# A change to a kernel

A Trainium2 kernel in Tile for eight cores. Each change is traced through the code before it is run; then its result is given, and at the end why.

## The inputs

From the reference program:

~~~python
D_MODEL = 1024
BATCH = 1
SEQ = 2048
DEPTH = 1
PLE_DIM = 256
MIX_WIDTH = D_MODEL
GDN_WIDTH = MIX_WIDTH // 2
HGRN_WIDTH = MIX_WIDTH - GDN_WIDTH
HEAD_DIM = 128
GDN_HEADS = GDN_WIDTH // HEAD_DIM
HGRN_HEADS = HGRN_WIDTH // HEAD_DIM
CONV_WIDTH = 4
GDN_CHUNK = 64
HGRN_CHUNK = 16
D_FF = 4 * D_MODEL
EPS = 1e-6
OFF_GDN_QKV = 0
OFF_GDN_Z = OFF_GDN_QKV + 3 * GDN_WIDTH
OFF_GDN_A = OFF_GDN_Z + GDN_WIDTH
OFF_GDN_B = OFF_GDN_A + GDN_HEADS
OFF_HG_F = OFF_GDN_B + GDN_HEADS
OFF_HG_I = OFF_HG_F + HGRN_WIDTH
OFF_HG_Q = OFF_HG_I + HGRN_WIDTH
OFF_HG_G = OFF_HG_Q + HGRN_WIDTH
IN_COLS = OFF_HG_G + HGRN_WIDTH
kernel_name = 'hymba_gdn_hgrn2_sandwich_ple'
_drawn_inputs = setup_float32
def setup_float32(seed: int = 0) -> dict:
    key = jax.random.key(0)
    ks = jax.random.split(key, 20)
    f32 = jnp.float32
    nrm = lambda k, shape, scale: scale * jax.random.normal(k, shape, f32)
    gain = lambda k, shape: 1.0 + 0.02 * jax.random.normal(k, shape, f32)
    return {
        'x': jax.random.normal(ks[0], (BATCH, SEQ, D_MODEL), f32),
        'p': jax.random.normal(ks[1], (DEPTH, BATCH, SEQ, PLE_DIM), f32),
        'pre_mix_norm': gain(ks[2], (DEPTH, D_MODEL)),
        'w_in': nrm(ks[3], (DEPTH, D_MODEL, IN_COLS), D_MODEL ** -0.5),
        'gdn_conv': nrm(ks[4], (DEPTH, CONV_WIDTH, 3 * GDN_WIDTH), CONV_WIDTH ** -0.5),
        'gdn_a_log': jnp.log(jax.random.uniform(ks[5], (DEPTH, GDN_HEADS), f32, 1.0, 16.0)),
        'gdn_dt_bias': nrm(ks[6], (DEPTH, GDN_HEADS), 0.1),
        'gdn_norm': gain(ks[7], (DEPTH, HEAD_DIM)),
        'hgrn_lb_logits': nrm(ks[8], (DEPTH, HGRN_WIDTH), 1.0),
        'hgrn_norm': gain(ks[9], (DEPTH, HEAD_DIM)),
        'w_out': nrm(ks[10], (DEPTH, MIX_WIDTH, D_MODEL), MIX_WIDTH ** -0.5),
        'post_mix_norm': gain(ks[11], (DEPTH, D_MODEL)),
        'pre_mlp_norm': gain(ks[12], (DEPTH, D_MODEL)),
        'w_mlp_up': nrm(ks[13], (DEPTH, D_MODEL, D_FF), D_MODEL ** -0.5),
        'w_mlp_down': nrm(ks[14], (DEPTH, D_FF, D_MODEL), D_FF ** -0.5),
        'post_mlp_norm': gain(ks[15], (DEPTH, D_MODEL)),
        'w_ple_proj': nrm(ks[16], (DEPTH, PLE_DIM, D_MODEL), PLE_DIM ** -0.5),
        'ple_norm': gain(ks[17], (DEPTH, D_MODEL)),
        'w_ple_gate': nrm(ks[18], (DEPTH, D_MODEL, D_MODEL), D_MODEL ** -0.5),
    }
def setup_float32(seed=0):
    import zlib
    import numpy as np
    out = dict(_drawn_inputs(seed))
    spreads = {}
    factors = {'gdn_a_log': 4.188,
     'gdn_dt_bias': 8.0,
     'gdn_norm': 21.2,
     'hgrn_norm': 15.867,
     'post_mix_norm': 10.544,
     'pre_mlp_norm': 14.339,
     'post_mlp_norm': 18.501,
     'ple_norm': 36.394}
    for name, (base, spread) in spreads.items():
        noise = np.random.default_rng([zlib.crc32(name.encode()), seed]).standard_normal(out[name].shape)
        drawn = base * np.exp(spread * noise) if base else spread * noise
        out[name] = __import__('jax').numpy.asarray(drawn.astype(out[name].dtype))
    for name, factor in factors.items():
        out[name] = (out[name] * factor).astype(out[name].dtype)
    return out
def setup_inputs():
    return {k: jnp.asarray(v).astype(jnp.bfloat16) for k, v in setup_float32(0).items()}
~~~

## The kernel

This version passes the check below. Parts that the changes do not touch are left out, as marked.

~~~python
import contextlib
import itertools
import numpy as np
import ml_dtypes
import concourse.bass as bass
import concourse.tile as tile
from concourse import mybir
from concourse.libnrt import PhysicalAddress, get_dma_mask_from_physical, logical_to_physical_core_id
from concourse.kernels.custom_comms.mesh import tile_mesh_allgather_device, tile_mesh_alltoall_device
BF = mybir.dt.bfloat16
F32 = mybir.dt.float32
U16 = mybir.dt.uint16
AF = mybir.ActivationFunctionType
OP = mybir.AluOpType
GROUPS = [list(range(8))]
EPS = 1e-6
def input_shard_spec():
    return {"p": (None, None, ("core_a", "core_b", "hbm"), None)}
def _constants():
    i = np.arange(128)
    eye = np.eye(128)
    neg = np.where(i[None, :] < i[:, None], -30000.0, 0.0)
# ... lines 23 to 28 left out
    U = i[:, None] <= i[None, :]
# ... lines 30 to 36 left out
    def __init__(self):
        self.now, self.events, self.tasks = 0.0, {}, []
    def add(self, prio, gen):
        self.tasks.append([prio, self.now, None, gen])
    def run(self, until=None):
        while self.tasks and not (until is not None and until in self.events):
# ... lines 43 to 65 left out
def kernel(tc, ins, outs):
    nc = tc.nc
    mm = nc.tensor.matmul
    V, A, G = nc.vector, nc.scalar, nc.gpsimd
    ins = {k: v.ap() for k, v in ins.items()}
# ... lines 71 to 77 left out
    hm_np = np.concatenate([np.ones((192, 1), np.float32), np.tile(blk, (8, 1))], axis=1)
    hm_np[:24, 0] = 0.0
    hm_d = nc.inline_tensor(hm_np, name="hm")
    FW = 260
    with contextlib.ExitStack() as es:
        cp = es.enter_context(tc.sbuf_pool(name="const", bufs=1))
        NW = 10
# ... lines 85 to 87 left out
        mp = mixes.enter_context(tc.sbuf_pool(name="mix", bufs=1))
        def ps(tag, dt=F32):
            return pp.tile([128, 512] if dt == F32 else [128, 1024], dt, tag=tag, bufs=3 if tag == "pd" else 5, name=tag)
        pid = nc.sync.partition_id()
        x = cp.tile([128, 2, 1024], BF, name="x")
        xh = mp.tile([24, 128], BF, name="xh")
        hm = mp.tile([24, 25], F32, name="hm")
# ... lines 95 to 100 left out
        wab = mp.tile([128, 8, 8], BF, name="wab")
        nc.sync.dma_start(out=wab[:], in_=wi[:, 2048:2056].rearrange("(k p) c -> p k c", p=128))
        ca = cp.tile([128, ca_np.shape[1]], BF, name="ca")
        cb = mp.tile([128, cb_np.shape[1]], BF, name="cb")
        cf = mp.tile([128, 384], F32, name="cf")
        vec = mp.tile([56, 128], BF, name="vec")
        vec2 = mp.tile([10, 128], BF, name="vec2")
        dtb = mp.tile([128, 4], BF, name="dtb")
        alog = mp.tile([128, 4], BF, name="alog")
# ... lines 110 to 124 left out
        def load_weights(*done):
            freed.update(done)
            while len(W) < len(order):
                i = len(W)
                if i >= NW and order[i - NW][0] not in freed:
                    return
                name, src, c0 = order[i]
                shape = [128, 4, 1024] if src is None else [128, 8, 512]
                t = wp.tile(shape, BF, tag="w", name="w_" + name)
                if src is None:
                    nc.sync.dma_start(out=t[:], in_=down[512 * c0:512 * c0 + 512, :].rearrange("(k p) c -> p k c", p=128))
                elif src == "ple":
                    nc.sync.dma_start(out=t[:, 0:4, :].rearrange("p (k a) c -> p k (a c)", k=2),
                                      in_=ins["w_ple_proj"][0].rearrange("(k p) c -> p k c", p=128))
                    nc.sync.dma_start(out=t[:, 4, :].rearrange("p (t c) -> p t c", t=2),
                                      in_=p_in[0, 0].rearrange("(t p) c -> p t c", p=128))
                else:
                    nc.sync.dma_start(out=t[:], in_=src[:, c0:c0 + 512].rearrange("(k p) c -> p k c", p=128))
                W[name] = t
                if name == "k":
                    nc.sync.dma_start(out=cf[:], in_=cf_d[:, :])
                    nc.sync.dma_start(out=cb[:], in_=cb_d[:, :])
                if name == "pl":
                    for n, k in enumerate(("ple_norm", "post_mix_norm", "post_mlp_norm")):
                        nc.sync.dma_start(out=bc[:, n, :], in_=ins[k][0].partition_broadcast(128))
        bc = cp.tile([128, 3, 1024], BF, name="bc")
        load_weights()
        negh = cp.tile([128, 16], F32, name="negh")
# ... lines 153 to 157 left out
        def b4(ap):
            return ap.unsqueeze(1).to_broadcast([128, 4, 128])
        def v4(ap):
            return ap.rearrange("p (h i) -> p h i", h=4)
        def hs(h):
            return slice(h * 128, h * 128 + 128)
        hnT = mp.tile([128, 8, 260], BF, name="hnT")
        junk = cp.tile([128, 512], BF, name="junk")
        xs = mp.tile([128, 2, 1024], BF, tag="sh0", name="xs")
        xhs = mp.tile([24, 128], BF, name="xhs")
        st = mp.tile([128, 12], F32, name="st")
        def sumsq(src, ssq, scr, eps):
            V.tensor_tensor_reduce(out=scr, in0=src, in1=src, scale=1 / 1024.0, scalar=eps, op0=OP.mult, op1=OP.add, accum_out=ssq)
        def rstd_pool(dst, ssq, npart):
            return G.tensor_tensor(out=dst, in0=ssq, in1=negh[:npart, 0:1], op=OP.pow)
        ET = mybir.EngineType
        with tc.manual_schedule(engines={ET.PE, ET.DVE, ET.Activation, ET.Pool}):
            vps = ps("pd", BF)
            vc = cp.tile([128, 56], F32, name="vc")
# ... lines 177 to 183 left out
            def ssq_half(t):
                A.activation(out=xs[:, t, 512:1024], in_=x[:, t, 512:1024], func=AF.Square, scale=1 / 32.0, accum_out=st[:, 2 + t:3 + t])
                sumsq(x[:, t, 0:512], st[:, t:t + 1], xs[:, t, 0:512], EPS)
            def ssq_sum(t):
                V.tensor_tensor(out=st[:, 4 + t:5 + t], in0=st[:, t:t + 1], in1=st[:, 2 + t:3 + t], op=OP.add)
                rstd_pool(st[:, 6 + t:7 + t], st[:, 4 + t:5 + t], 128)
            def scale(t):
                V.tensor_scalar(out=xs[:, t, :], in0=x[:, t, :], scalar1=st[:, 6 + t:7 + t], scalar2=None, op0=OP.mult)
                for k in range(8):
                    nc.tensor.transpose(tvs[t][:, k, :], xs[:, t, hs(k)], ident)
            def evac_a(t):
                for k in range(4):
                    A.activation(out=hnT[:, k, 4 + 128 * t:132 + 128 * t], in_=tvs[t][:, k, :], func=AF.Copy, scale=pmix[:, k:k + 1])
            def evac_v(t):
                return V.tensor_tensor(out=hnT[:, 4:8, 4 + 128 * t:132 + 128 * t], in0=tvs[t][:, 4:8, :],
                                       in1=pmix[:, 4:8].unsqueeze(2).to_broadcast([128, 4, 128]), op=OP.mult)
            ssq_half(0)
            ssq_sum(0)
# ... lines 202 to 216 left out
            V.tensor_tensor(out=hnT[:, :, 1:4], in0=tph[:, 0:24].rearrange("p (r k) -> p k r", r=3),
                            in1=pmix.unsqueeze(2).to_broadcast([128, 8, 3]), op=OP.mult)
            evac_v(1)
            def hn(k, t):
                return hnT[:, k, 4 + 128 * t:132 + 128 * t]
            beta = mp.tile([128, 8], F32, name="beta")
            ax = mp.tile([128, 2, 4], F32, name="ax")
            ab = mp.tile([128, 2, 4], F32, name="ab")
            ae = mp.tile([128, 2, 4], F32, name="ae")
            na = mp.tile([128, 4], F32, name="na")
# ... lines 227 to 230 left out
            abv = abp[:, 0:16].rearrange("p (t c) -> p t c", t=2)
            V.tensor_tensor(out=ax[:], in0=abv[:, :, 0:4], in1=dtb[:].unsqueeze(1).to_broadcast([128, 2, 4]), op=OP.add)
            last_dve = V.tensor_copy(out=ab[:], in_=abv[:, :, 4:8])
            A.activation(out=na[:], in_=alog[:], func=AF.Exp)
# ... lines 235 to 239 left out
        dg = mp.tile([128, 48, 128], BF, tag="sh4", name="dg")
        def diags(c0, c1, on_act=False):
            for ct in range(c0, c1):
                for j in range(4):
                    n = j * 12 + ct
                    if on_act:
                        A.activation(out=dg[:, n, :], in_=ident, func=AF.Copy, scale=vc[:, n:n + 1])
                    else:
                        V.tensor_scalar(out=dg[:, n, :], in0=ident, scalar1=vc[:, n:n + 1], scalar2=None, op0=OP.mult)
        def diags_pool(c0):
            for j in range(4):
                n = j * 12 + c0
                G.tensor_tensor(out=dg[:, n:n + 4, :], in0=ident.unsqueeze(1).to_broadcast([128, 4, 128]),
                                in1=vc[:, n:n + 4].unsqueeze(2).to_broadcast([128, 4, 128]), op=OP.mult)
        with tc.issue_after(last_dve.ins):
            diags(4, 6)
        nrm = cp.tile([128, 2], F32, name="nrm")
        pmlp = cp.tile([128, 8], F32, name="pmlp")
        def late_vectors():
            vps = ps("pc", BF)
            nc.tensor.transpose(vps[:, 0:10], vec2[:], ident[0:10, 0:10])
            V.tensor_copy(out=pmlp[:], in_=vps[:, 0:8])
            V.tensor_scalar(out=nrm[:], in0=vps[:, 8:10], scalar1=0.5, scalar2=None, op0=OP.mult)
        Q = [[], []]
        def new_q(t):
            q = mp.tile([128, 512], BF, tag=f"Q{t}", bufs=4, name="Q")
            G.tensor_copy(out=v4(q[:]), in_=b4(ident))
            Q[t].append(q)
        with tc.issue_after(last_pool.ins):
# ... lines 269 to 272 left out
        beg = mp.tile([128, 8], F32, name="beg")
        bh = mp.tile([128, 8], F32, name="bh")
        ge = mp.tile([128, 24], F32, name="ge")
        etail, cd = ge[:, 8:16], ge[:, 16:24]
        DT = [mp.tile([128, 512], BF, name=f"DT{t}") for t in range(2)]
        DS = [mp.tile([128, 512], BF, name=f"DS{t}") for t in range(2)]
        Er = [mp.tile([128, 512], BF, name=f"Er{t}") for t in range(2)]
        last_lo = {}
        def g_gates():
            g = mp.tile([128, 2, 4], F32, name="g")
            gv = g[:].rearrange("p t h -> p (t h)")
            V.scalar_tensor_tensor(out=ax[:], in0=ax[:], scalar=0.0, in1=ae[:], op0=OP.max, op1=OP.add)
            V.scalar_tensor_tensor(out=g[:], in0=ax[:], scalar=-1.0, in1=na[:].unsqueeze(1).to_broadcast([128, 2, 4]),
                                   op0=OP.mult, op1=OP.mult)
            gh = mp.tile([128, 8], BF, name="gh")
            ghf = mp.tile([128, 16], F32, name="ghf")
# ... lines 289 to 291 left out
            gU = mp.tile([128, 16, 128], BF, tag="sh1", name="gU")
            last_lo[0] = G.tensor_tensor(out=gU[:, 8:16, :], in0=Ub.unsqueeze(1).to_broadcast([128, 8, 128]),
                            in1=ghf[:, 8:16].unsqueeze(2).to_broadcast([128, 8, 128]), op=OP.mult)
            for n in range(8):
                V.tensor_scalar(out=gU[:, n, :], in0=Ub, scalar1=ghf[:, n:n + 1], scalar2=None, op0=OP.mult)
# ... lines 297 to 305 left out
            for t in range(2):
# ... lines 307 to 312 left out
                A.activation(out=DT[t][:], in_=dp[:], func=AF.Exp)
                G.tensor_tensor(out=v4(DS[t][:]), in0=v4(DT[t][:]), in1=b4(nstrict), op=OP.mult)
                yield 800, 0
                ep = ps("pc")
                mm(ep[:], lhsT=ones, rhs=hi, start=True, stop=False)
                mm(ep[:], lhsT=ones, rhs=lo, start=False, stop=True)
                A.activation(out=Er[t][:], in_=ep[:], func=AF.Exp)
                yield 550, 0
            yield 0, 2200
            yield "set", "gates"
        S = {w: mp.tile([128, 4, 256], BF, name=f"sil_{w}") for w in "kqv"}
        cbase = {"k": 4, "q": 0, "v": 8}
        cv, last_sil, last_th = {}, {}, {}
        def conv(w, h, pre):
            if h % 2 == 0:
                cv[0] = ps("pd")
            cvp = cv[0]
            for j in range(4):
                mm(cvp[:, (h % 2) * 256:(h % 2) * 256 + 256], lhsT=dg[:, j * 12 + cbase[w] + h, :],
                   rhs=pre[:, j:j + 256], start=j == 0, stop=j == 3)
            if h % 2 == 1:
                th = mp.tile([128, 512], F32, tag="th", bufs=2, name="th")
                last_th[0] = A.activation(out=th[:], in_=cvp[:], func=AF.Tanh, scale=0.5)
                last_sil[0] = V.scalar_tensor_tensor(out=S[w][:, h - 1:h + 1, :].rearrange("p a b -> p (a b)"),
                                       in0=th[:], scalar=1.0, in1=cvp[:], op0=OP.add, op1=OP.mult)
        def g_dense():
            units = [(w, h) for w in ("k", "f", "hq", "v") for h in range(4)]
            units += [("i", 0), ("i", 1)] + [("q", h) for h in range(4)]
            pend, pr2 = None, {}
            for w, h in units + [(None, 0)]:
                post = None
                if w in ("k", "q", "v"):
                    pr = ps("pd")
                    for k in range(8):
                        mm(pr[:, 0:259], lhsT=W[w][:, k, hs(h)], rhs=hnT[:, k, 1:260], start=k == 0, stop=k == 7)
                    pre = mp.tile([128, 260], BF, tag="pre", bufs=3, name="pre")
                    if w == "k" and h < 2:
                        pre_done = V.tensor_copy(out=pre[:, 0:259], in_=pr[:, 0:259])
                        if h:
                            with tc.issue_after(pre_done.ins):
                                diags(6, 8)
                            with tc.issue_after(last_lo[0].ins):
                                diags_pool(8)
                    else:
                        A.copy(out=pre[:, 0:259], in_=pr[:, 0:259])
                    post = (w, h, pre)
# ... lines 359 to 377 left out
                if w:
                    yield (2100 if w == "i" else 1060), 0
                else:
                    yield 0, 900
                if pend:
# ... lines 383 to 387 left out
        rr = mp.tile([128, 2, 8], F32, name="rr")
        rb = mp.tile([128, 2, 8], BF, name="rb")
        def l2cols(n, s):
            sq = mp.tile([128, 4, 256], BF, tag="sq", bufs=1, name="sq")
            if n:
                A.activation(out=sq[:], in_=s[:], func=AF.Square)
            else:
                V.tensor_tensor(out=sq[:], in0=s[:], in1=s[:], op=OP.mult)
            yield
            sp = ps("pc")
            for t in range(2):
                for h in range(4):
                    mm(sp[:, 4 * t + h:4 * t + h + 1], lhsT=sq[:, h, hs(t)], rhs=ones[:, 0:1], start=True, stop=True)
            if n:
                V.tensor_scalar(out=rr[:, n, :], in0=sp[:, 0:8], scalar1=128 * EPS, scalar2=512 * EPS * EPS, op0=OP.mult, op1=OP.add)
                return
            V.tensor_scalar(out=rr[:, n, :], in0=sp[:, 0:8], scalar1=4 * EPS, scalar2=None, op0=OP.add)
            G.tensor_tensor(out=rr[:, n, :], in0=rr[:, n, :], in1=negh[:, 0:8], op=OP.pow)
        def row_scale(dst, src, n, t):
            bp = ps("pc")
            for h in range(4):
                mm(bp[:, hs(h)], lhsT=rb[:, n, 4 * t + h:4 * t + h + 1].to_broadcast([128, 128]),
                   rhs=ident, start=True, stop=True)
            V.tensor_tensor(out=dst[:, :, hs(t)], in0=src[:, :, hs(t)], in1=v4(bp[:]), op=OP.mult)
        kT, qT, vT = S["k"], S["q"], S["v"]
        kb = mp.tile([128, 4, 256], BF, tag="sh5", name="kb")
        kbg = mp.tile([128, 2, 4, 128], BF, tag="kbg", name="kbg")
        kt = mp.tile([128, 2, 4, 128], BF, tag="kt", name="kt")
        vb = mp.tile([128, 2, 4, 128], BF, tag="vb", name="vb")
        qg = mp.tile([128, 2, 4, 128], BF, name="qg")
        NT, QK, Y = [None, None], [None, None], [None, None]
        def colb(ap, t):
            return ap[:, 4 * t:4 * t + 4].unsqueeze(2).to_broadcast([128, 4, 128])
        def g_k():
            yield "wait", "sil_k"
# ... lines 423 to 429 left out
            for t in range(2):
# ... lines 431 to 436 left out
                n = mp.tile([128, 512], BF, name=f"NT{t}")
# ... lines 438 to 441 left out
        def g_kt():
            yield "wait", "NT1"
            for t in range(2):
                tp = ps("pc", BF)
                tv = tp[:].rearrange("p (a h c) -> p a h c", a=2, h=4)
                for h in range(4):
                    nc.tensor.transpose(tv[:, 0, h, :], kT[:, h, hs(t)], ident)
                V.tensor_tensor(out=kbg[:, t], in0=tv[:, 0], in1=colb(beg, t), op=OP.mult)
                for h in range(4):
                    A.activation(out=kt[:, t, h, :], in_=tv[:, 0, h, :], func=AF.Copy, scale=etail[:, 4 * t + h:4 * t + h + 1])
                yield 260, 800
            yield "set", "kt"
        def g_vt():
            yield "wait", "sil_v"
            yield 0, 1300
            for t in range(2):
                tp = ps("pc", BF)
                tv = tp[:].rearrange("p (a h c) -> p a h c", a=2, h=4)
                for h in range(4):
                    nc.tensor.transpose(tv[:, 1, h, :], vT[:, h, hs(t)], ident)
                V.tensor_tensor(out=vb[:, t], in0=tv[:, 1], in1=colb(bh, t), op=OP.mult)
                yield 260, 800
            yield "wait", "kt"
            yield "set", "kv"
        def q_g(t):
            V.tensor_tensor(out=qg[:, t], in0=qT[:, :, hs(t)], in1=v4(Er[t][:]), op=OP.mult)
        def q_k(t):
            qkp = ps("pc")
            for h in range(4):
                mm(qkp[:, hs(h)], lhsT=kT[:, h, hs(t)], rhs=qT[:, h, hs(t)], start=True, stop=True)
            QK[t] = mp.tile([128, 512], BF, name=f"QK{t}")
            V.tensor_tensor(out=QK[t][:], in0=qkp[:], in1=DT[t][:], op=OP.mult)
        def g_inv(t):
            yield "wait", f"NT{t}"
            yield 0, 1000
            zp = ps("pc", BF)
            for h in range(4):
                nc.tensor.transpose(zp[:, hs(h)], NT[t][:, hs(h)], ident)
            Z = mp.tile([128, 512], BF, tag=f"Z{t}", bufs=2, name="Z")
            A.copy(out=Z[:], in_=zp[:, 0:512])
            V.copy_predicated(out=v4(Q[t][0][:]), mask=b4(masks[0]).bitcast(U16), data=v4(NT[t][:]))
            yield 260, 1000
            for lv in range(6):
                q = Q[t][lv]
# ... lines 486 to 489 left out
                if s < 32:
                    V.copy_predicated(out=v4(Q[t][lv + 1][:]), mask=b4(masks[lv + 1]).bitcast(U16), data=v4(tp[:]))
                else:
                    for c in range(0, 128, 2 * s):
                        A.copy(out=v4(Q[t][lv + 1][:])[c:c + s, :, c + s:c + 2 * s], in_=v4(tp[:])[c:c + s, :, c + s:c + 2 * s])
                zp = ps("pc")
                for h in range(4):
                    mm(zp[:, hs(h)], lhsT=q[:, hs(h)], rhs=Z[:, hs(h)], start=True, stop=True)
                Z = mp.tile([128, 512], BF, tag=f"Z{t}", bufs=2, name="Z")
# ... lines 499 to 501 left out
                yield 520, 900
            yp = ps("pc")
            for h in range(4):
                mm(yp[:, hs(h)], lhsT=Z[:, hs(h)], rhs=Q[t][6][:, hs(h)], start=True, stop=True)
            Y[t] = mp.tile([128, 512], BF, name=f"Y{t}")
            V.tensor_tensor(out=v4(Y[t][:]), in0=v4(yp[:]), in1=b4(ident), op=OP.add)
            yield 260, 900
            yield "set", f"Y{t}"
        uw = mp.tile([128, 2, 4, 256], BF, tag="sh0", name="uw")
        A1 = mp.tile([128, 4, 128], BF, name="A1")
        B1 = mp.tile([128, 4, 128], BF, name="B1")
        A2T = mp.tile([128, 4, 128], BF, name="A2T")
        H = {}
        def get_snd():
            if "snd" not in H:
                H["snd"] = mp.tile([128, 8, FW], BF, tag="f", name="snd")
                G.memset(H["snd"][:, :, 257:FW], 0.0)
            return H["snd"][:].rearrange("p (h e) f -> p h e f", e=2)
        def g_state():
            yield "wait", "kv"
            for t in range(2):
                yield "wait", f"Y{t}"
                for hp in range(2):
# ... lines 525 to 529 left out
                    dst = uw[:, t, 2 * hp:2 * hp + 2, :].rearrange("p a b -> p (a b)")
                    (A.copy if hp else V.tensor_copy)(out=dst, in_=up_[:])
                    yield 260, 0
                yield 0, 800
# ... lines 534 to 556 left out
            for h in range(4):
                mm(btp[:, hs(h)], lhsT=A2T[:, h, :], rhs=B1[:, h, :], start=True, stop=False)
                mm(btp[:, hs(h)], lhsT=kt[:, 1, h, :], rhs=uw[:, 1, h, 0:128], start=False, stop=True)
            A.copy(out=sndv[:, :, 0, 0:128], in_=v4(atp[:]))
            A.copy(out=sndv[:, :, 1, 0:128], in_=v4(atp[:]))
            V.tensor_copy(out=sndv[:, :, :, 128:192], in_=btp[:].rearrange("p (h e c) -> p h e c", h=4, e=2))
            yield 780, 900
            yield "set", "gdn"
        f = mp.tile([128, 4, 256], F32, tag="f", name="f")
        KR = mp.tile([128, 4, 256], BF, name="KR")
        QP = mp.tile([128, 4, 256], BF, name="QP")
        hq = mp.tile([128, 4, 256], BF, tag="hq", name="hq")
        hv = mp.tile([128, 2, 512], BF, name="hv")
        att = [mp.tile([128, 512], BF, name=f"att{t}") for t in range(2)]
        HB1 = mp.tile([128, 4, 128], BF, name="HB1")
        def hproj(w, h, p_):
            c = h % 2
            for k in range(8):
                mm(p_[:, c * 256:(c + 1) * 256], lhsT=W[w][:, k, hs(h)], rhs=hnT[:, k, 4:260], start=k == 0, stop=k == 7)
            if h == 3:
                load_weights(w)
            if c == 0:
                return
            th = mp.tile([128, 512], F32, tag="th", bufs=2, name="th")
            last_th[0] = A.activation(out=th[:], in_=p_[:], func=AF.Tanh, scale=0.5)
            hsl = slice(h - 1, h + 1)
            if w == "f":
                V.tensor_scalar(out=f[:, hsl, :].rearrange("p a b -> p (a b)"), in0=th[:], scalar1=0.5, scalar2=0.5,
                                op0=OP.mult, op1=OP.add)
                V.tensor_scalar(out=KR[:, hsl, :].rearrange("p a b -> p (a b)"), in0=th[:], scalar1=-0.5, scalar2=0.5,
                                op0=OP.mult, op1=OP.add)
            else:
                V.scalar_tensor_tensor(out=hq[:, hsl, :].rearrange("p a b -> p (a b)"), in0=th[:], scalar=1.0, in1=p_[:],
                                       op0=OP.add, op1=OP.mult)
        def g_hgrn():
            yield "wait", "fq"
            yield 0, 1300
            def hlevel(kk, qq, s):
                for t in range(2):
                    lp = ps("pc")
                    for h in range(4):
                        mm(lp[:, hs(h)], lhsT=kk[:, h, hs(t)], rhs=qq[:, h, hs(t)], start=True, stop=True)
                    av, lv_ = v4(att[t][:]), v4(lp[:])
                    if s == 0:
                        V.tensor_tensor(out=av, in0=lv_, in1=b4(ident), op=OP.mult)
                    elif s < 32:
                        V.copy_predicated(out=av, mask=b4(masks[s.bit_length() - 1]).bitcast(U16), data=lv_)
                    else:
                        for c in range(0, 128, 2 * s):
                            A.copy(out=av[c:c + s, :, c + s:c + 2 * s], in_=lv_[c:c + s, :, c + s:c + 2 * s])
            late_vectors()
            hlevel(KR, hq, 0)
            V.tensor_tensor(out=QP[:], in0=hq[:], in1=f[:], op=OP.mult)
            yield 520, 2000
            T = f[:].rearrange("p h n -> p (h n)")
            for lv in range(7):
                s = 1 << lv
                hlevel(KR, QP, s)
                qv = QP[:].rearrange("p h (b e s) -> p (h b) e s", e=2, s=s)
                kv = KR[:].rearrange("p h (b e s) -> p (h b) e s", e=2, s=s)
                Tv = T.rearrange("p (b e) -> p b e", e=2)
                nb = 512 // s
                G.tensor_tensor(out=kv[:, :, 0, :], in0=kv[:, :, 0, :],
                                in1=Tv[:, :, 1:2].to_broadcast([128, nb, s]), op=OP.mult)
                (V if lv >= 3 else G).tensor_tensor(out=qv[:, :, 1, :], in0=qv[:, :, 1, :],
                                in1=Tv[:, :, 0:1].to_broadcast([128, nb, s]), op=OP.mult)
                Tn = mp.tile([128, nb], F32, tag=f"T{lv % 2}", name="Tn")
                V.tensor_tensor(out=Tn[:], in0=Tv[:, :, 0], in1=Tv[:, :, 1], op=OP.mult)
                T = Tn[:]
                yield 520, 2300
                if lv == 0:
                    yield "set", "fdead"
            Th = T.rearrange("p (h t) -> p h t", t=2)
            H["Th"] = Th
            krt = mp.tile([128, 2, 4, 128], BF, tag="hq", name="krt")
            tpk = ps("pc", BF)
# ... lines 633 to 647 left out
            for h in range(4):
                V.scalar_tensor_tensor(out=sndv[:, h, :, 192:256], in0=HB1[:, h, :].rearrange("p (e c) -> p e c", e=2),
                                       scalar=Th[:, h, 1:2], in1=hb2p[:, hs(h)].rearrange("p (e c) -> p e c", e=2),
                                       op0=OP.mult, op1=OP.add)
            V.tensor_tensor(out=sndv[:, :, :, 256:257], in0=Th[:, :, 0:1].unsqueeze(2).to_broadcast([128, 4, 2, 1]),
                            in1=Th[:, :, 1:2].unsqueeze(2).to_broadcast([128, 4, 2, 1]), op=OP.mult)
            yield 520, 1500
            yield "set", "hgrn"
        def g_exchange():
            S0 = mp.tile([128, 8, 128], BF, tag="kbg", name="S0")
            rcv = mp.tile([128, 8, FW], BF, tag="sh1", name="rcv")
            Ss = mp.tile([128, 8, 128], BF, tag="vb", name="Ss")
            late = mp.tile([128, 6144], BF, tag="sh4", name="late")
            gz = late[:, 0:2048].rearrange("p (t c) -> p t c", t=2)
            V.memset(Ss[:, 0, :], 0.0)
            tile_mesh_alltoall_device(tc, rcv[:], H["snd"][:], replica_groups=GROUPS)
            def zg(n, t):
                zp = ps("pd")
                w = "zg"[n]
                for k in range(8):
                    mm(zp[:], lhsT=hn(k, t), rhs=W[w][:, k, :], start=k == 0, stop=k == 7)
                    if k % 2 and k < 7:
                        yield
                th = mp.tile([128, 512], F32, tag="th", bufs=2, name="th")
                A.activation(out=th[:], in_=zp[:], func=AF.Tanh, scale=0.5)
                gates.append(lambda: V.scalar_tensor_tensor(out=gz[:, t, n * 512:(n + 1) * 512], in0=th[:], scalar=1.0,
                                                            in1=zp[:], op0=OP.add, op1=OP.mult))
                yield
            gates = []
            def gate():
                gates.pop(0)()
            PT, PG, RG, RH = [None, None], [None, None], [None, None], [None, None]
            QP2 = late[:, 5632:6144].rearrange("p (h c) -> p h c", h=4)
            P2 = late[:, 3072:3584]
            def pt_(t):
                pp_ = ps("pc")
                for h in range(4):
                    mm(pp_[:, hs(h)], lhsT=uw[:, t, h, 128:256], rhs=QK[t][:, hs(h)], start=True, stop=True)
                PT[t] = late[:, 2048 + 512 * t:2560 + 512 * t]
                V.tensor_tensor(out=PT[t], in0=qg[:, t].rearrange("p h c -> p (h c)"), in1=pp_[:], op=OP.subtract)
            def p2_():
                p2p = ps("pc")
                for h in range(4):
                    mm(p2p[:, hs(h)], lhsT=A1[:, h, :], rhs=PT[1][:, hs(h)], start=True, stop=True)
                A.copy(out=P2, in_=p2p[:])
                PG[0], PG[1] = PT[0], P2
            def rg_(t):
                rg = ps("pc")
                for h in range(4):
                    if t:
                        mm(rg[:, hs(h)], lhsT=PT[1][:, hs(h)], rhs=B1[:, h, :], start=True, stop=False)
                    mm(rg[:, hs(h)], lhsT=QK[t][:, hs(h)], rhs=uw[:, t, h, 0:128], start=t == 0, stop=True)
                RG[t] = late[:, 3584 + 1024 * t:4096 + 1024 * t]
                A.copy(out=RG[t], in_=rg[:])
            def rh_(t):
                rh = ps("pc")
                for h in range(4):
                    if t:
                        mm(rh[:, hs(h)], lhsT=QP[:, h, 128:256], rhs=HB1[:, h, :], start=True, stop=False)
                    mm(rh[:, hs(h)], lhsT=att[t][:, hs(h)], rhs=hv[:, t, hs(h)], start=t == 0, stop=True)
                RH[t] = late[:, 4096 + 1024 * t:4608 + 1024 * t]
                A.copy(out=RH[t], in_=rh[:])
            G.tensor_tensor(out=QP2, in0=QP[:, :, 128:256], in1=H["Th"][:, :, 0:1].to_broadcast([128, 4, 128]), op=OP.mult)
            l2 = l2cols(1, qT)
            z0 = zg(0, 0)
            next(l2)
            next(z0)
            q_g(1)
            q_k(1)
            q_k(0)
            q_g(0)
            for _ in z0:
                pass
            next(l2, None)
            pt_(1)
            pt_(0)
            rg_(0)
            rh_(0)
            rh_(1)
            gate()
            p2_()
            rg_(1)
            fill = itertools.chain(zg(1, 0), zg(0, 1))
            pl = ple()
            next(pl)
            for c in range(7):
                sp = ps("pc")
                mm(sp[:, 0:64], lhsT=rcv[:, c, 0:128], rhs=Ss[:, c, 0:64], start=True, stop=True)
                V.scalar_tensor_tensor(out=Ss[:, c + 1, 64:128], in0=Ss[:, c, 64:128], scalar=rcv[:, c, 256:257],
                                       in1=rcv[:, c, 192:256], op0=OP.mult, op1=OP.add)
                V.tensor_tensor(out=Ss[:, c + 1, 0:64], in0=sp[:, 0:64], in1=rcv[:, c, 128:192], op=OP.add)
                next(fill, None)
            tile_mesh_alltoall_device(tc, S0[:], Ss[:], replica_groups=GROUPS)
            gate()
            for _ in pl:
                pass
            for _ in fill:
                pass
            load_weights("z")
            def rest():
                for _ in zg(1, 1):
                    pass
                load_weights("g")
            return S0, gz, PG, RG, RH, QP2, rest, gates
        mixT = cp.tile([128, 8, 256], BF, name="mixT")
        def heads_mm(t):
            ops, ss = [], mp.tile([128, 24], F32, tag="ss", bufs=2, name="ss")
            for n in range(2):
                op_ = ps("pc")
                mm(op_[:], lhsT=ident, rhs=(RG if n == 0 else RH)[t], start=True, stop=True)
                for h in range(4):
                    if n == 0:
                        l = PG[t][:, hs(h)]
                    else:
                        l = QP2[:, h, :] if t else QP[:, h, 0:128]
                    mm(op_[:, hs(h)], lhsT=l, rhs=S0[:, 2 * h:2 * h + 2, 64 * n:64 * n + 64], start=False, stop=True,
                       skip_group_check=True)
                sq = mp.tile([128, 512], F32, tag=("KR", "sq", "sil_v", "sil_q")[2 * t + n], name="osq")
                if t:
                    for h in range(4):
                        A.activation(out=sq[:, hs(h)], in_=op_[:, hs(h)], func=AF.Square, accum_out=ss[:, 4 * n + h:4 * n + h + 1])
                else:
                    A.activation(out=sq[:], in_=op_[:], func=AF.Square)
                    V.tensor_reduce(out=ss[:, 4 * n:4 * n + 4], in_=v4(sq[:]), axis=mybir.AxisListType.X, op=OP.add)
                heads_rstd(t, n, ss)
                ops.append(op_)
            return ops, ss
        def heads_rstd(t, n, ss):
            c = slice(8 + 4 * n, 12 + 4 * n)
            if n:
                V.tensor_scalar(out=ss[:, c], in0=ss[:, 4:8], scalar1=1 / 128.0, scalar2=EPS, op0=OP.mult, op1=OP.add)
            else:
                V.scalar_tensor_tensor(out=ss[:, c], in0=ss[:, 0:4], scalar=1 / 128.0, in1=rr[:, 1, 4 * t:4 * t + 4],
                                       op0=OP.mult, op1=OP.add)
            G.tensor_tensor(out=ss[:, 16 + 4 * n:20 + 4 * n], in0=ss[:, c], in1=negh[:, 0:4], op=OP.pow)
        def heads_norm(t, ops, ss):
            mx = mp.tile([128, 8, 128], BF, tag="sh5" if t == 0 else "sil_k", name="mx")
            for n in (0, 1):
                V.tensor_tensor(out=mx[:, 4 * n:4 * n + 4, :].rearrange("p h c -> p (h c)"), in0=ops[n][:],
                                in1=gz[:, t, n * 512:(n + 1) * 512], op=OP.mult)
            return mx, ss
        def heads_out(t, mx, ss):
            def scale(h0, h1):
                V.tensor_tensor(out=mx[:, h0:h1], in0=mx[:, h0:h1],
                                in1=ss[:, 16 + h0:16 + h1].unsqueeze(2).to_broadcast([128, h1 - h0, 128]), op=OP.mult)
            scale(0, 4)
            for h in (4, 5):
# ... lines 795 to 797 left out
            for n in range(2):
                for k in range(4):
                    nc.tensor.transpose(tps[n][:, hs(k)], mx[:, 4 * n + k, :], ident)
            done = V.tensor_scalar(out=mixT[:, 0:4, hs(t)], in0=v4(tps[0][:, 0:512]), scalar1=nrm[:, 0:1], scalar2=None, op0=OP.mult)
            A.activation(out=mixT[:, 4:8, hs(t)], in_=v4(tps[1][:, 0:512]), func=AF.Copy, scale=nrm[:, 1:2])
            return done
        def out_mm(t):
            res = [ps("pd") for n in range(2)]
            for n in range(2):
                for k in range(8):
                    mm(res[n][:], lhsT=mixT[:, k, hs(t)], rhs=W[f"o{n}"][:, k, :], start=k == 0, stop=k == 7)
                yield res
        ee = cp.tile([128, 2, 1024], BF, name="ee")
        s2 = cp.tile([128, 64], F32, name="s2")
        def rstd_pow(c, eps=EPS):
            V.tensor_scalar(out=s2[:, c + 2:c + 3], in0=s2[:, c:c + 1], scalar1=s2[:, c + 1:c + 2], scalar2=eps, op0=OP.add, op1=OP.add)
            G.tensor_tensor(out=s2[:, c + 3:c + 4], in0=s2[:, c + 2:c + 3], in1=negh[:, 0:1], op=OP.pow)
            return s2[:, c + 3:c + 4]
        def square(yp, n, c):
            A.activation(out=junk[:, 0:512], in_=yp, func=AF.Square, scale=1 / 32.0, accum_out=s2[:, c + n:c + n + 1])
        def sl(n):
            return slice(512 * n, 512 * n + 512)
        def ple():
            pT = mp.tile([128, 2, 256], BF, tag="kt", name="pT")
            ptp = ps("pc", BF)
            w_pl = W["pl"][:, 0:4, :].rearrange("p (k a) c -> p k (a c)", k=2)
            pt = W["pl"][:, 4, :].rearrange("p (t c) -> p t c", t=2)
            for t in range(2):
                for k in range(2):
                    nc.tensor.transpose(ptp[:, k * 256 + t * 128:k * 256 + t * 128 + 128], pt[:, t, hs(k)], ident)
            A.copy(out=pT[:].rearrange("p k c -> p (k c)"), in_=ptp[:, 0:512])
            yield
            for t in range(2):
                for n in range(2):
                    yp = ps("pc")
                    for k in range(2):
                        mm(yp[:], lhsT=pT[:, k, hs(t)], rhs=w_pl[:, k, sl(n)], start=k == 0, stop=k == 1)
                    square(yp[:], n, 48 + 4 * t)
                    V.tensor_tensor(out=ee[:, t, sl(n)], in0=yp[:], in1=bc[:, 0, sl(n)], op=OP.mult)
            load_weights("pl")
        def g_start():
            yield "set", "start"
        em.add(0, g_start())
        em.add(0, g_gates())
        em.add(1, g_inv(0))
        em.add(2, g_inv(1))
        em.add(1, g_state())
        em.add(2, g_k())
        em.add(3, g_hgrn())
        em.add(4, g_kt())
        em.add(1, g_vt())
        em.add(5, g_dense())
        em.run()
        with tc.manual_schedule(engines={ET.PE, ET.DVE, ET.Activation, ET.Pool}):
            S0, gz, PG, RG, RH, QP2, rest, gates = g_exchange()
            r0 = heads_mm(0)
            n0 = heads_norm(0, *r0)
# ... lines 855 to 864 left out
        mixes.close()
        q = es.enter_context(tc.sbuf_pool(name="post", bufs=1))
        def psq(tag, dt=F32):
            return ps("pd" if tag == "u" else "pc", dt)
        w_gt = []
        for n in range(2):
            t_ = q.tile([128, 8, 512], BF, name=f"w_gt{n}")
            nc.scalar.dma_start(out=t_[:], in_=ins["w_ple_gate"][0][:, 512 * n:512 * n + 512].rearrange("(k p) c -> p k c", p=128))
            w_gt.append(t_)
        h1 = q.tile([128, 2, 1024], F32, name="h1")
        hb = q.tile([128, 2, 1024], BF, name="hb")
        hT = q.tile([128, 8, 256], BF, name="hT")
        uT = q.tile([128, 32, 256], BF, name="uT")
        oT = q.tile([128, 8, 256], BF, name="oT")
        def weigh(yp, n, row):
            yw = cp.tile([128, 512], BF, tag=f"yw{n}", bufs=2, name="yw")
            V.tensor_tensor(out=yw[:], in0=yp[:], in1=bc[:, row, 512 * n:512 * n + 512], op=OP.mult)
            return yw
        def norm_parts(ys, row, c, eps=EPS):
            square(ys[0][:], 0, c)
            y0 = weigh(ys[0], 0, row)
            square(ys[1][:], 1, c)
            r = rstd_pow(c, eps)
            yws = [y0, weigh(ys[1], 1, row)]
            dr = cp.tile([128, 128], BF, tag="dr", bufs=2, name="dr")
            V.tensor_scalar(out=dr[:], in0=ident, scalar1=r, scalar2=None, op0=OP.mult)
            return yws, r, dr
        def turn(src, t):
            tps = [psq("t") for half in range(2)]
            for k in range(8):
                mm(tps[k // 4][:, hs(k % 4)], lhsT=src[:, t, hs(k)], rhs=ident, start=k % 4 == 0, stop=True,
                   skip_group_check=True)
            return tps
        def turn_add(tp, yw, dr):
            for k in range(4):
                mm(tp[:, hs(k)], lhsT=yw[:, hs(k)], rhs=dr[:], start=False, stop=True, skip_group_check=True)
        def g_ple():
            yield "wait", "hT1"
            for t in range(2):
                with tc.issue_after(mixed.ins):
                    r = rstd_pow(48 + 4 * t)
                    V.tensor_scalar(out=ee[:, t, :], in0=ee[:, t, :], scalar1=r, scalar2=0.5, op0=OP.mult, op1=OP.mult)
        def out_turn(t, tps, yws, dr):
            for half in range(2):
                tp = tps[half]
                turn_add(tp, yws[half], dr)
                if half:
                    done = V.tensor_tensor(out=hT[:, 4:8, hs(t)], in0=v4(tp[:]),
                                           in1=pmlp[:, 4:8].unsqueeze(2).to_broadcast([128, 4, 128]), op=OP.mult)
                else:
                    for k in range(4):
                        A.activation(out=hT[:, k, hs(t)], in_=tp[:, hs(k)], func=AF.Copy, scale=pmlp[:, k:k + 1])
            return done
        def out_rest(t, yws, r, done):
            c = 8 * t
            with tc.issue_after(done.ins):
                for n in range(2):
                    V.scalar_tensor_tensor(out=h1[:, t, sl(n)], in0=yws[n][:], scalar=r, in1=x[:, t, sl(n)], op0=OP.mult, op1=OP.add)
                    square(h1[:, t, sl(n)], n, c + 4)
                    V.tensor_copy(out=hb[:, t, sl(n)], in_=h1[:, t, sl(n)])
                V.tensor_scalar(out=s2[:, c + 6:c + 7], in0=s2[:, c + 4:c + 5], scalar1=s2[:, c + 5:c + 6], scalar2=EPS,
                                op0=OP.add, op1=OP.add)
                V.scalar_tensor_tensor(out=s2[:, c + 7:c + 8], in0=s2[:, c + 6:c + 7], scalar=EPS, in1=s2[:, c + 6:c + 7],
                                       op0=OP.mult, op1=OP.mult)
# ... lines 929 to 945 left out
        def g_up(t):
            yield "wait", f"hT{t}"
            for n in range(8):
# ... lines 949 to 952 left out
                ru = q.tile([128, 512], BF, tag="ru", bufs=3, name="ru")
                A.activation(out=ru[:], in_=up_[:], func=AF.Relu)
                V.tensor_tensor(out=uT[:, 4 * n:4 * n + 4, hs(t)], in0=v4(ru[:]), in1=v4(ru[:]), op=OP.mult)
                if t:
                    load_weights(f"u{n}")
                yield 2100, 0
            yield "set", f"uT{t}"
        def g_down(t):
# ... lines 961 to 964 left out
            for n in range(2):
                yp = psq("d")
                ys.append(yp)
                for kk in range(0, 32, 4):
                    if n and kk == 24:
                        tps = turn(hb, t)
                    for k in range(kk, kk + 4):
                        mm(yp[:], lhsT=uT[:, k, hs(t)], rhs=W[f"d{k // 4}"][:, k % 4, sl(n)], start=k == 0, stop=k == 31)
                    if kk < 28 or not n:
                        yield 1050, 0
# ... lines 975 to 977 left out
            for half in range(2):
                tp = tps[half]
                turn_add(tp, yws[half], dr)
                A.copy(out=oT[:, 4 * half:4 * half + 2, hs(t)], in_=v4(tp[:])[:, 0:2])
                done = V.tensor_copy(out=oT[:, 4 * half + 2:4 * half + 4, hs(t)], in_=v4(tp[:])[:, 2:4])
            with tc.issue_after(done.ins):
                for n in range(2):
                    V.scalar_tensor_tensor(out=h1[:, t, sl(n)], in0=yws[n][:], scalar=r, in1=h1[:, t, sl(n)], op0=OP.mult, op1=OP.add)
            yield 520, 700
            for c0, w in ((0, 512), (512, 256), (768, 256)) if t else ((0, 512), (512, 512)):
                if c0 and not t:
                    yield "wait", "down1"
                yp = psq("u")
                for k in range(8):
                    mm(yp[:, 0:w], lhsT=oT[:, k, hs(t)], rhs=w_gt[c0 // 512][:, k, c0 % 512:c0 % 512 + w], start=k == 0, stop=k == 7)
                cs = slice(c0, c0 + w)
                th = q.tile([128, 512], F32, tag="th2", bufs=2, name="th2")
                A.activation(out=th[:, 0:w], in_=yp[:, 0:w], func=AF.Tanh, scale=0.5)
                V.scalar_tensor_tensor(out=th[:, 0:w], in0=th[:, 0:w], scalar=1.0, in1=ee[:, t, cs], op0=OP.add, op1=OP.mult)
                fin = q.tile([128, w], BF, tag=f"fin{w}", bufs=3 if w == 512 else 2, name="fin")
                V.tensor_tensor(out=fin[:], in0=th[:, 0:w], in1=h1[:, t, cs], op=OP.add)
                gat = q.tile([128, 8, w], BF, tag=f"gat{w}", bufs=2, name="gat")
                if c0 or t:
                    last.append((t, cs, fin, gat))
                else:
                    tile_mesh_allgather_device(tc, gat[:], fin[:], "R P F -> S P R F", replica_groups=GROUPS)
                    nc.sync.dma_start(out=ovs[t][:, :, cs], in_=gat[:])
# ... lines 1005 to 1033 left out
~~~

## The check

Each version is built for the chip and then run in the instruction-level simulator with its race detector on. The run must end, and the outputs must be finite and agree with the reference within bounds. A version can fail by a data race, a semaphore race, a deadlock, NaN or inf, wrong values, a read of memory that it has not written, or a refusal by the build. The simulator fills memory that was never written with NaN and refuses most reads of bytes that still belong to an earlier tile. Tile gives a tile its slot at its first write; tiles of one tag take their slots in the order in which the code first writes them, while other ready work may be reordered; a deadlock over slots is found when the kernel is built. The race detector takes semaphore waits and drains, with what follows from them, as order. Queue order serves between TensorE's matmuls and transposes, except in the row-tile case below; on another engine it does not order a compute instruction's write after an earlier compute instruction's read, whatever the distance. It also counts as data races, when nothing orders them, two engines on one PSUM bank and 32-partition quadrant, reads included; two matmuls from different row tiles of one tiling mode into one bank and quadrant; and two Pool instructions in which different Q7 cores both read or both write the same 16 partitions, the cores being counted from each operand's start partition. A wait on an engine's compute instruction covers its earlier compute instructions. Most reads of SBUF or PSUM bytes last written under another tensor's name are refused, padding included.

## Change 1, to the kernel above

~~~diff
--- before.py
+++ after.py
@@ -331,7 +331,7 @@
                 mm(cvp[:, (h % 2) * 256:(h % 2) * 256 + 256], lhsT=dg[:, j * 12 + cbase[w] + h, :],
                    rhs=pre[:, j:j + 256], start=j == 0, stop=j == 3)
             if h % 2 == 1:
-                th = mp.tile([128, 512], F32, tag="th", bufs=2, name="th")
+                th = mp.tile([128, 512], F32, tag="th", bufs=3, name="th")
                 last_th[0] = A.activation(out=th[:], in_=cvp[:], func=AF.Tanh, scale=0.5)
                 last_sil[0] = V.scalar_tensor_tensor(out=S[w][:, h - 1:h + 1, :].rearrange("p a b -> p (a b)"),
                                        in0=th[:], scalar=1.0, in1=cvp[:], op0=OP.add, op1=OP.mult)
@@ -464,7 +464,7 @@
             yield "wait", "kt"
             yield "set", "kv"
         def q_g(t):
-            V.tensor_tensor(out=qg[:, t], in0=qT[:, :, hs(t)], in1=v4(Er[t][:]), op=OP.mult)
+            G.tensor_tensor(out=qg[:, t], in0=qT[:, :, hs(t)], in1=v4(Er[t][:]), op=OP.mult)
         def q_k(t):
             qkp = ps("pc")
             for h in range(4):
@@ -577,7 +577,7 @@
                 load_weights(w)
             if c == 0:
                 return
-            th = mp.tile([128, 512], F32, tag="th", bufs=2, name="th")
+            th = mp.tile([128, 512], F32, tag="th", bufs=3, name="th")
             last_th[0] = A.activation(out=th[:], in_=p_[:], func=AF.Tanh, scale=0.5)
             hsl = slice(h - 1, h + 1)
             if w == "f":
@@ -668,7 +668,7 @@
                     mm(zp[:], lhsT=hn(k, t), rhs=W[w][:, k, :], start=k == 0, stop=k == 7)
                     if k % 2 and k < 7:
                         yield
-                th = mp.tile([128, 512], F32, tag="th", bufs=2, name="th")
+                th = mp.tile([128, 512], F32, tag="th", bufs=3, name="th")
                 A.activation(out=th[:], in_=zp[:], func=AF.Tanh, scale=0.5)
                 gates.append(lambda: V.scalar_tensor_tensor(out=gz[:, t, n * 512:(n + 1) * 512], in0=th[:], scalar=1.0,
                                                             in1=zp[:], op0=OP.add, op1=OP.mult))
@@ -707,15 +707,15 @@
                     mm(rh[:, hs(h)], lhsT=att[t][:, hs(h)], rhs=hv[:, t, hs(h)], start=t == 0, stop=True)
                 RH[t] = late[:, 4096 + 1024 * t:4608 + 1024 * t]
                 A.copy(out=RH[t], in_=rh[:])
-            G.tensor_tensor(out=QP2, in0=QP[:, :, 128:256], in1=H["Th"][:, :, 0:1].to_broadcast([128, 4, 128]), op=OP.mult)
             l2 = l2cols(1, qT)
             z0 = zg(0, 0)
             next(l2)
             next(z0)
             q_g(1)
+            q_g(0)
+            G.tensor_tensor(out=QP2, in0=QP[:, :, 128:256], in1=H["Th"][:, :, 0:1].to_broadcast([128, 4, 128]), op=OP.mult)
             q_k(1)
             q_k(0)
-            q_g(0)
             for _ in z0:
                 pass
             next(l2, None)
@@ -724,7 +724,6 @@
             rg_(0)
             rh_(0)
             rh_(1)
-            gate()
             p2_()
             rg_(1)
             fill = itertools.chain(zg(1, 0), zg(0, 1))
@@ -738,6 +737,7 @@
                 V.tensor_tensor(out=Ss[:, c + 1, 0:64], in0=sp[:, 0:64], in1=rcv[:, c, 128:192], op=OP.add)
                 next(fill, None)
             tile_mesh_alltoall_device(tc, S0[:], Ss[:], replica_groups=GROUPS)
+            gate()
             gate()
             for _ in pl:
                 pass
@@ -833,7 +833,7 @@
                     for k in range(2):
                         mm(yp[:], lhsT=pT[:, k, hs(t)], rhs=w_pl[:, k, sl(n)], start=k == 0, stop=k == 1)
                     square(yp[:], n, 48 + 4 * t)
-                    V.tensor_tensor(out=ee[:, t, sl(n)], in0=yp[:], in1=bc[:, 0, sl(n)], op=OP.mult)
+                    (G if n else V).tensor_tensor(out=ee[:, t, sl(n)], in0=yp[:], in1=bc[:, 0, sl(n)], op=OP.mult)
             load_weights("pl")
         def g_start():
             yield "set", "start"
~~~

### Trace

1. The hunks, in order.
   - `conv`: tag "th" goes from `bufs=2` to `bufs=3`, tile [128, 512] F32, 2 KiB per partition.
   - `q_g`: the product into `qg[:, t]` moves from `V` to `G`; operands `qT`, `Er[t]`, `qg`.
   - `hproj` and `zg`: the same "th" change.
   - `g_exchange`: `QP2` product moved after `q_g(1)`, `q_g(0)`; `q_g(0)` now precedes `q_k`.
   - The first `gate()` moves from before `p2_()` to after the second all-to-all.
   - `ple`: the product into `ee[:, t, sl(n)]` goes to `G` when n is 1; its `in0` is `yp[:]`, from `ps("pc")`.

2. Tag "th". All three printed sites now say 3, so the tag is consistent there. The growth is one slot of 2 KiB per partition in pool "mix". The total cannot be formed from the print, since the lines that set the widths of `ca` and `cb` are left out. The space question stays open, but nothing printed shows an overflow.

3. `q_g` on Pool. `qT` is `S["q"]`, an `mp` tile in SBUF, bf16 [128, 4, 256], sliced to [128, 4, 128]. `Er[t]` is an `mp` tile [128, 512] viewed [128, 4, 128], written by `A.activation(out=Er[t][:], in_=ep[:], func=AF.Exp)`. `qg[:, t]` is SBUF [128, 4, 128]. No PSUM operand appears, so the operands are legal for Pool. All three start at partition 0, so each Q7 core reads and writes its own 16 partitions. The reader is `pt_(t)`, whose `V.tensor_tensor` takes `qg[:, t]`; the two engines are joined by a semaphore that Tile derives from the tile access. This change closes on the operands being SBUF.

4. Moved `QP2`. It reads `QP[:, :, 128:256]` and `H["Th"]`, both finished by `g_hgrn` before `g_exchange` is called after `em.run()`. It writes `late[:, 5632:6144]`; `pt_` writes 2048 to 3072, `P2` 3072 to 3584, `RG` 3584 to 4096 and 4608 to 5120, `RH` 4096 to 4608 and 5120 to 5632. The ranges are disjoint. First use of `QP2` is `heads_mm(1)`, later. Closed by those column ranges.

5. Moved `gate()`. Does a "pd" or "th" slot cycle arise? `zg(0, 0)` holds one "pd" bank and one th slot until its gate. `fill` is `zg(1, 0)` then `zg(0, 1)`. Each generator yields at k = 1, 3, 5, then once after the th and append: four yields. `fill` is advanced seven times in the c loop: trips 0 to 3 finish `zg(1, 0)`, trips 4 to 6 issue six matmuls of `zg(0, 1)`. So before the gates three "pd" banks are held: `zg(0, 0)`, `zg(1, 0)`, `zg(0, 1)`. Tag "pd" has `bufs=3`; all three fit. Earlier "pd" holders were consumed in the dense phase.

6. The th slots at that point: `zg(0, 0)` and `zg(1, 0)` hold two; the third th is written only when `for _ in fill` resumes, after two `gate()` calls. Three slots suffice. Both gates are issued after `tile_mesh_alltoall_device(tc, S0[:], Ss[:], ...)` on the Vector stream; neither is needed by that exchange. `gates.pop(0)` keeps the order. The closures capture `t`, `n`, `th`, `zp` of their own generator frame, so late execution keeps the right values. Two gates are popped as before, leaving the later ones in `gates` for the returned list.

7. The `ple` product. The lines are `yp = ps("pc")` and `(G if n else V).tensor_tensor(out=ee[:, t, sl(n)], in0=yp[:], in1=bc[:, 0, sl(n)], op=OP.mult)`. `ps` allocates from `pp`, and matmuls write `yp`; the Trainium skill, in the PSUM page, says TensorE writes only PSUM, so `yp` is a PSUM tile. First trip t = 0, n = 0: Vector, legal. Second trip t = 0, n = 1: Pool with `in0` in PSUM. Trips t = 1, n = 0 and n = 1 repeat this, so two Pool instructions read PSUM. The same page states that GpSimd cannot touch PSUM and that a Pool instruction with a PSUM operand fails the compiler back end's verifier.

8. Could something divert the instruction? `G` is `nc.scalar, nc.gpsimd` unpacked as `V, A, G = nc.vector, nc.scalar, nc.gpsimd`, a concrete engine, so no engine choice is left to Tile. `G` elsewhere in the printed kernel reads only SBUF tiles. `pl` is advanced by `next(pl)` and then drained by `for _ in pl`, so all four trips are traced at build.

9. Weighing. The Pool read of `yp` is certain on every schedule and is met while the kernel is built, before any instruction runs. The slot and ordering changes close on the counts in steps 5 and 6; the space growth is unresolved but would fail under the same heading. The forecast is a refusal by the build, at the `ple` product with n = 1.

Verdict before the run: the build refuses it (chance of passing: 2 in 100).

### Result

The version was refused by the build.

~~~text
ValueError: I-1389 (InstTensorTensor): ins[0], tensor 'pc_1385', is in PSUM, which the Pool engine (nc.gpsimd) cannot read or write, and the compiler refuses it. Issue this instruction on nc.vector or nc.scalar, or give it a tensor in SBUF
~~~

## Why change 1 failed

Another version passed the same check. Against the failing version:

~~~diff
--- before.py
+++ after.py
@@ -833,7 +833,7 @@
                     for k in range(2):
                         mm(yp[:], lhsT=pT[:, k, hs(t)], rhs=w_pl[:, k, sl(n)], start=k == 0, stop=k == 1)
                     square(yp[:], n, 48 + 4 * t)
-                    (G if n else V).tensor_tensor(out=ee[:, t, sl(n)], in0=yp[:], in1=bc[:, 0, sl(n)], op=OP.mult)
+                    V.tensor_tensor(out=ee[:, t, sl(n)], in0=yp[:], in1=bc[:, 0, sl(n)], op=OP.mult)
             load_weights("pl")
         def g_start():
             yield "set", "start"
~~~

The message names `pc_1385` as `ins[0]` of an `InstTensorTensor` on `nc.gpsimd`. In `ple`, `yp = ps("pc")` takes its tile from `pp`, and `mm(yp[:], ...)` writes it, so it is a PSUM tile. The changed line is `(G if n else V).tensor_tensor(out=ee[:, t, sl(n)], in0=yp[:], ...)`. At `n` = 0 it is a Vector instruction, which may read PSUM. At `n` = 1 the same line becomes a Pool instruction with `in0=yp[:]`.

The deciding rule stands in the message, and the Trainium skill's PSUM page says the same: GpSimd cannot access PSUM, and an instruction with such an operand is refused. Of the Pool instructions that the change adds, this is the only one with a PSUM operand. `q_g` on `G` takes `qT`, `Er[t]` and `qg`, all in `mp`, and the message does not concern them.

The repair's one hunk puts `V.tensor_tensor` back for both values of `n`. That removes the illegal operand, so it is a cure and does not merely silence the check. The repaired version, with the deeper "th" tag, `q_g` on Pool and the moved `gate()` call still in place, passed.

On a chip. The build refuses this version, so no program exists and nothing reaches a chip.

The trace in hindsight. The forecast was right, for the right cause. Step 7 decided it: `yp` comes from `ps("pc")`, and at `n` = 1 the reader is Pool.

Step 8 is false where it says "`G` is `nc.scalar, nc.gpsimd` unpacked": `G` is `nc.gpsimd` alone. Step 8's "`G` elsewhere in the printed kernel reads only SBUF tiles" is true of the printed uses; it says nothing of the lines left out.

Recounted, step 5's four yields per `zg`, seven advances and three "pd" banks hold, as do step 4's column ranges. Step 5's "Earlier "pd" holders were consumed in the dense phase" rested partly on left-out lines of `g_dense`.

The repaired version's pass settles step 2's open space question and the slot order with the moved gate for this check.

To carry over. When a change moves an elementwise instruction to `nc.gpsimd`, trace every operand to the pool it was allocated from, for each value of a selector such as `G if n else V`; one PSUM operand is enough for a refusal.
